# A change to a kernel

A Trainium2 kernel in raw Bass. Each change is traced through the code before it is run; then its result is given, and at the end why.

## The inputs

From the reference program:

~~~python
D_MODEL = 1024
BATCH = 1
SEQ = 512
DEPTH = 1
GDN_HEADS = 4
GDN_HEAD_DIM = 128
GDN_WIDTH = GDN_HEADS * GDN_HEAD_DIM
CONV_WIDTH = 4
GDN_CHUNK = 64
DSA_HEADS = 4
DSA_HEAD_DIM = 128
DSA_WIDTH = DSA_HEADS * DSA_HEAD_DIM
Q_RANK = 256
KV_RANK = 256
IDX_HEADS = 16
IDX_DIM = 64
IDX_TOPK_MAX = 256
Q_BLOCK = 128
REL_BUCKETS = 32
REL_MAX_DIST = 1024
PEER_HEADS = 8
PEER_KEYS = 128
PEER_EXPERTS = PEER_KEYS * PEER_KEYS
PEER_KEY_DIM = 256
PEER_TOPK = 16
PEER_BLOCK = 128
MIX_WIDTH = GDN_WIDTH + DSA_WIDTH
IN_SPLIT_SIZES = (GDN_WIDTH, GDN_WIDTH, GDN_WIDTH, GDN_WIDTH, GDN_HEADS, GDN_HEADS,
                  Q_RANK, KV_RANK, IDX_DIM, IDX_HEADS)
IN_WIDTH = sum(IN_SPLIT_SIZES)
EPS = 1e-6
F32 = jnp.float32
kernel_name = "hybrid_gdn_dsa_peer_block"
_drawn_inputs = setup_inputs
def setup_inputs(seed: int = 0) -> dict:
    key = jax.random.key(seed)
    ks = jax.random.split(key, 24)
    nrm = lambda k, shape, s: jax.random.normal(k, shape, F32) * s
    gain = lambda k, shape: 1.0 + 0.02 * jax.random.normal(k, shape, F32)
    dt = jnp.exp(jax.random.uniform(ks[4], (DEPTH, GDN_HEADS), F32, math.log(1e-3), math.log(1e-1)))
    return {
        "x": nrm(ks[0], (BATCH, SEQ, D_MODEL), 1.0),
        "ln1_g": gain(ks[1], (DEPTH, D_MODEL)),
        "w_in": nrm(ks[2], (DEPTH, D_MODEL, IN_WIDTH), D_MODEL ** -0.5),
        "conv_w": nrm(ks[3], (DEPTH, CONV_WIDTH, 3 * GDN_WIDTH), CONV_WIDTH ** -0.5),
        "a_log": jnp.log(jax.random.uniform(ks[5], (DEPTH, GDN_HEADS), F32, 1.0, 16.0)),
        "dt_bias": dt + jnp.log(-jnp.expm1(-dt)),
        "gdn_norm_g": gain(ks[6], (DEPTH, GDN_HEAD_DIM)),
        "q_norm_g": gain(ks[7], (DEPTH, Q_RANK)),
        "kv_norm_g": gain(ks[8], (DEPTH, KV_RANK)),
        "w_q_up": nrm(ks[9], (DEPTH, Q_RANK, DSA_WIDTH), Q_RANK ** -0.5),
        "w_qidx_up": nrm(ks[10], (DEPTH, Q_RANK, IDX_HEADS * IDX_DIM), Q_RANK ** -0.5),
        "w_kv_up": nrm(ks[11], (DEPTH, KV_RANK, 2 * DSA_WIDTH), KV_RANK ** -0.5),
        "idx_ln_g": gain(ks[12], (DEPTH, IDX_DIM)),
        "idx_ln_b": nrm(ks[13], (DEPTH, IDX_DIM), 0.02),
        "w_out": nrm(ks[14], (DEPTH, MIX_WIDTH, D_MODEL), MIX_WIDTH ** -0.5),
        "ln2_g": gain(ks[15], (DEPTH, D_MODEL)),
        "peer_w_query": nrm(ks[16], (DEPTH, D_MODEL, PEER_HEADS * PEER_KEY_DIM), D_MODEL ** -0.5),
        "peer_sub_keys_1": nrm(ks[17], (DEPTH, PEER_HEADS, PEER_KEYS, PEER_KEY_DIM // 2), (PEER_KEY_DIM // 2) ** -0.5),
        "peer_sub_keys_2": nrm(ks[18], (DEPTH, PEER_HEADS, PEER_KEYS, PEER_KEY_DIM // 2), (PEER_KEY_DIM // 2) ** -0.5),
        "peer_u": nrm(ks[19], (DEPTH, PEER_EXPERTS, D_MODEL), D_MODEL ** -0.5),
        "peer_v": nrm(ks[20], (DEPTH, PEER_EXPERTS, D_MODEL), PEER_HEADS ** -0.5),
        "rel_bias": nrm(ks[21], (REL_BUCKETS, DSA_HEADS), 0.5),
        "final_g": gain(ks[22], (D_MODEL,)),
    }
def setup_inputs(seed=0):
    import zlib
    import numpy as np
    out = dict(_drawn_inputs(seed))
    spreads = {}
    factors = {'gdn_norm_g': 21.178,
     'q_norm_g': 3.041,
     'kv_norm_g': 5.239,
     'idx_ln_g': 3.426,
     'idx_ln_b': 3.719,
     'final_g': 7.969,
     'ln2_g': 7.972}
    for name, (base, spread) in spreads.items():
        noise = np.random.default_rng([zlib.crc32(name.encode()), seed]).standard_normal(out[name].shape)
        drawn = base * np.exp(spread * noise) if base else spread * noise
        out[name] = __import__('jax').numpy.asarray(drawn.astype(out[name].dtype))
    for name, factor in factors.items():
        out[name] = (out[name] * factor).astype(out[name].dtype)
    return out
~~~

## The kernel

This version passes the check below. Parts that the changes do not touch are left out, as marked.

~~~python
from contextlib import ExitStack
import math
import numpy as np
import concourse.bass as bass
from concourse import mybir
F32 = mybir.dt.float32
F32R = mybir.dt.float32r
U32 = mybir.dt.uint32
BF16 = mybir.dt.bfloat16
F16 = mybir.dt.float16
GATE_SCALE = 2.0 ** 15
ACT = mybir.ActivationFunctionType
# ... lines 13 to 15 left out
T = 512
NB = T // P
D = 1024
DC = D // P
# ... lines 20 to 32 left out
PAD = CONV - 1
OWN = NB - 1
EARLY_DOTS = 104
DENSE = NB - 1
# ... lines 37 to 39 left out
NPROJ = 21
# ... lines 41 to 53 left out
def constants():
# ... lines 55 to 72 left out
    for level in range(LEVELS):
        w = 1 << level
        low = lambda r, c: (r // (2 * w) == c // (2 * w)) & (r // w % 2 == 1) & (c // w % 2 == 0)
        if level == 0:
            chunk[:, K_M0] = low(r, c)
        chunk[:, K_MT + level] = low(c, r)
# ... lines 79 to 94 left out
class Tables:
# ... lines 96 to 98 left out
        self.bank = [outer.enter_context(nc.psum_tensor(f"bank{i}", [P, T], F32)) for i in range(6)]
# ... lines 100 to 114 left out
    def per_block(self, k):
        return self.chunk(k).unsqueeze(1).to_broadcast([P, NB, CHUNK])
def blocks(ap):
    return ap.rearrange("p (b c) -> p b c", b=NB)
def in_stage(t, a, x, proj, conv, hi, lo, x_hi, x_lo, sq, spare, parts):
# ... lines 120 to 123 left out
    (gains_in, ones_in, rest_in, w_high, w_low, summed, stored, high, low, rough_high, rough_low, squared,
     paired, added, rooted, inverted, normed) = (t.sem("in_" + k) for k in (
         "gains_in", "ones_in", "rest_in", "w_high", "w_low", "summed", "stored", "high", "low", "rough_high",
# ... lines 127 to 132 left out
    slots = [proj[:, NPROJ - DC + c, PAD:PAD + T] for c in range(DC)]
# ... lines 134 to 138 left out
    bank = lambda i: t.bank[i % 4]
    with nc.Block() as block:
# ... lines 141 to 155 left out
        def _(act):
# ... lines 157 to 165 left out
            def highs(cs):
                for c in cs:
                    act.wait_ge(normed, c + 1)
                    f(hi[:, c, :], slots[c], ACT.Copy).then_inc(high, 1)
# ... lines 170 to 220 left out
        def _(dve):
# ... lines 222 to 228 left out
            def norms(cs):
                for c in cs:
                    stt(slots[c], x[:, c, :], weight(c), inv, ALU.mult, ALU.mult).then_inc(normed, 1)
# ... lines 232 to 278 left out
        def _(pool):
            for c in range(DC):
                pool.wait_ge(high, c + 1)
                nc.gpsimd.tensor_tensor(lo[:, c, :], slots[c], hi[:, c, :].bitcast(F32), ALU.subtract).then_inc(low, 1)
        @block.tensor
        def _(pe):
            mm = nc.tensor.matmul
            for i in range(NPROJ):
# ... lines 287 to 291 left out
                highs, lows, high_made, low_made = (x_hi, x_lo, rough_high, rough_low) if i < LEAD else (hi, lo, high, low)
# ... lines 293 to 321 left out
class Tail:
    OUT, LEAD, N = DC, 4, DC + 2 * PH
    def __init__(self, t, x, mix, hi, lo, x_hi, x_lo, qy, raw, whi, wlo, inv, w_out, w_query, u, u_hi, u_lo, ahead):
# ... lines 325 to 330 left out
        (self.w_high, self.w_low, self.w_low_first, self.summed, self.delta_high, self.delta_low, self.unit_low,
         self.out_stored, self.x_high, self.x_low, self.squared, self.acc, self.added, self.rooted, self.inverted,
         self.normed, self.high, self.low, self.q_stored) = (t.sem("tail_" + k) for k in (
             "w_high", "w_low", "w_low_first", "summed", "delta_high", "delta_low", "unit_low",
             "out_stored", "x_high", "x_low", "squared", "acc", "added", "rooted", "inverted",
             "normed", "high", "low", "q_stored"))
# ... lines 337 to 433 left out
    def gpsimd(self, pool):
# ... lines 435 to 443 left out
        for c in range(DC):
            pool.wait_ge(self.high, c + 1)
            tt(self.lo[:, c, :], self.y[:, c, :], self.hi[:, c, :].bitcast(F32), ALU.subtract).then_inc(self.low, 1)
    def products(self, pe, i, cs):
        mm, s, bank = self.t.nc.tensor.matmul, i % 2, self.bank(i)
        if cs[0] == 0:
            pe.wait_ge(self.w_low_first, i + 1)
        for c in cs:
# ... lines 452 to 454 left out
            elif i == 0 and c == H:
                pe.wait_ge(self.unit_low, NB * H)
# ... lines 457 to 461 left out
    def grouped(self, pe, i):
        mm, s, bank = self.t.nc.tensor.matmul, i % 2, self.bank(i)
        early = self.OUT <= i < self.OUT + self.LEAD
        high, low = (self.x_hi, self.x_lo) if early else (self.hi, self.lo)
# ... lines 466 to 480 left out
        for c in range(DC):
            if i == self.OUT:
                pe.wait_ge(self.x_low, c + 1)
            elif i == self.OUT + self.LEAD:
                pe.wait_ge(self.low, c + 1)
            last = mm(bank[:], self.whi[:, s, w[c]], low[:, c, :], start=False, stop=c == DC - 1)
# ... lines 487 to 496 left out
def mixer_stage(t, proj, conv, mix, hi, lo, qy, raw, front, tail, first_tiles, a_in):
# ... lines 498 to 521 left out
    units = [(b, h) for b in range(NB) for h in range(H)]
# ... lines 523 to 526 left out
    with ExitStack() as ctx:
# ... lines 528 to 530 left out
        ab = sb("ab", [P, NB, 8])
# ... lines 532 to 539 left out
        w_idx = sb("w_idx", [P, NB, IH])
# ... lines 541 to 543 left out
        HALF = NB * CHUNK
        half0, half1 = slice(0, HALF), slice(HALF, 2 * HALF)
        halves = (slice(0, CHUNK), slice(CHUNK, P))
        square = [slice(b * CHUNK, (b + 1) * CHUNK) for b in range(NB)]
# ... lines 548 to 583 left out
        def by_block(ap, width=P):
            return lambda h: ap.rearrange("p (b h) -> p b h", h=H)[:, :, h:h + 1].to_broadcast([P, NB, width])
        with nc.Block() as block:
# ... lines 587 to 611 left out
            def _(pool):
# ... lines 613 to 621 left out
                for b in range(1, NB):
# ... lines 623 to 628 left out
                def sum_bias(b):
                    S, o = (b + 1) * P, (NB - 1 - b) * P
# ... lines 631 to 653 left out
            def _(dve):
# ... lines 655 to 673 left out
                link(tt_(r3(xa), ab[:, :, 0:H], v[:, V_DTB:V_DTB + H].unsqueeze(1).to_broadcast([P, NB, H]), ALU.add))
# ... lines 675 to 691 left out
                tt_(r3(g_neg), r3(sp_), ea[:, 0:H].unsqueeze(1).to_broadcast([P, NB, H]), ALU.mult).then_inc(s["chain"], 1)
# ... lines 693 to 770 left out
                u4 = mt_u.rearrange("p h (b c) -> p h b c", b=NB)
# ... lines 772 to 787 left out
                def logits(u):
                    b, h = units[u]
                    S, o = (b + 1) * P, (NB - 1 - b) * P
# ... lines 791 to 969 left out
            def _(pe):
                mm, tr = nc.tensor.matmul, nc.tensor.transpose
                ident, ones = t.c(C_ID), t.c(C_ONES)
                for b in range(NB):
# ... lines 974 to 1001 left out
                def products(h):
# ... lines 1003 to 1005 left out
                    for src, bank in ((k, 1), (conv[:, 2 * H + h, :], 2)):
                        for b in range(NB):
# ... lines 1008 to 1011 left out
                    for b in range(NB):
# ... lines 1013 to 1076 left out
                for h in range(H):
# ... lines 1078 to 1086 left out
                    for b in range(NB):
# ... lines 1088 to 1127 left out
                for h in range(H):
# ... lines 1129 to 1135 left out
                    for b in range(NB):
# ... lines 1137 to 1140 left out
                    for b in range(NB):
# ... lines 1142 to 1227 left out
def value_layer(t, raw, v_d, gates_d, active_d, w_own, ahead, v_hi, v_lo, w, w_hi, w_lo, own, kept, x, last_d, out_d, small):
    nc = t.nc
    N = PK
    RING = 4
# ... lines 1232 to 1237 left out
    LATE = 4 * (SLOTS - EARLY_DOTS)
# ... lines 1239 to 1246 left out
    y = x[:].rearrange("p c t -> p (c t)").rearrange("p (b n) -> p b n", b=NB)
# ... lines 1248 to 1259 left out
    def sync(sp):
        def eight(i, z, head):
# ... lines 1262 to 1264 left out
            if not head:
                sp.dma_start(gate[z], gates_d[:, :, bass.ds(8 * u, 8), :]).then_inc(ld_g[z], 16)
            for k in range(4 if head else 0, 8):
# ... lines 1268 to 1289 left out
    def scalar(act):
        def eight(i, z, head):
            u = 2 * i + z
            for k in range(2 if head else 0, 8):
# ... lines 1294 to 1298 left out
        def gelus(u):
            if u == LATE // 8:
                act.wait_ge(dot, SLOTS)
                late = slice(EARLY_DOTS, SLOTS)
# ... lines 1303 to 1324 left out
    def gpsimd(pool):
        for k in range(RING, N):
            pool.wait_ge(added, k - RING + 1)
            ahead["gather"]([k])
            m = EARLY_DOTS + RING + (k - RING) // 4
# ... lines 1330 to 1333 left out
    def vector(dve, first_weights):
        def minus(out, a, high, done):
            nc.vector.tensor_tensor(out, a, high.bitcast(F32), ALU.subtract).then_inc(done, 1)
        def eight(i, z, head):
            u = 2 * i + z
            dve.wait_ge(ld_g[z], 16 * (i + 1))
            def own_rows(k):
                e, j, turn = 8 * u + k, k % 4, 2 * u + k // 4 + 1
                if k % 4 == 0 and not (isinstance(i, int) and 8 * u >= LATE):
                    r = 2 * z + k // 4
                    column = EARLY_DOTS + 2 * u + k // 4
                    dve.wait_ge(u_rows_in[r], 16 * (EARLY_DOTS // RING + i + 1))
# ... lines 1346 to 1349 left out
                if not (head and k == 0):
# ... lines 1351 to 1353 left out
            for k in range(8):
# ... lines 1355 to 1357 left out
                if not (head and k < 2):
# ... lines 1359 to 1365 left out
                if head and k == 1:
# ... lines 1367 to 1369 left out
                if not (head and k == 0):
                    own_rows(k)
        def weights(u):
            if u == LATE // 8 + 1:
                dve.wait_ge(late_gelu, 1)
                late = slice(EARLY_DOTS, SLOTS)
# ... lines 1376 to 1435 left out
def route_stage(t, x, qy, y, hi, lo, raw, front, back, u_hi, u_lo, u_d, gates_d, active_d, v_d, eidx, w_own, ahead, last_d, out_d):
    nc = t.nc
    N = PK
    BODY, BODIES = 16, (4, DENSE, 1)
    BRIDGE = 4
    START = (0, NB * BODY + BRIDGE, (NB + DENSE) * BODY + BRIDGE, NB * BODY)
    LAST = N - START[2]
    TOK = 8
    RING = 4
# ... lines 1445 to 1452 left out
    s = {n: t.sem("rt_" + n) for n in (
        "chain", "picked", "scores", "taken", "tops", "exps", "listed", "chosen", "turned", "slots_t", "slots",
        "iota", "hots", "hot", "placed", "moved", "gelu", "kept")}
    with ExitStack() as ctx:
# ... lines 1457 to 1491 left out
        def run(eng, step):
            for i in range(BODIES[0]):
                for j in range(BODY):
                    step(0, i, j, i == 0)
            for j in range(BRIDGE):
                step(3, 0, j, True)
            for j in range(BODY):
                step(1, 0, j, True)
            with eng.Fori(1, BODIES[1]) as i:
                for j in range(BODY):
# ... lines 1502 to 1504 left out
        def number(phase, i, j):
            return START[phase] + BODY * i + j
        def turn(phase, i, j):
            return START[phase] // 4 + BODY // 4 * i + j // 4
        def tokens(i):
            return slice(OWN * P, (OWN + 1) * P) if i == 0 else slice((i - 1) * P, i * P)
        def low_wait(eng, phase, i, j):
            if phase in (0, 3):
                eng.wait_ge(u_low, number(phase, i, j) + 1)
            else:
                eng.wait_ge(u_low_late, number(phase, i, j) + 1 - START[1])
        with nc.Block() as block:
            @block.sync
            def _(sp):
# ... lines 1519 to 1523 left out
                def four(i, late, base):
                    for par in range(4):
                        e = 4 * i + par
                        sp.wait_ge(u_low_late if late else u_low, e - 3 - base)
                        load(e, par)
                        store(e - 6, (par - 6) % 4)
                for e in range(4, 8):
                    sp.wait_ge(u_low, e - 3)
                    load(e, e % 4)
                    if e >= 6:
                        store(e - 6, e - 6)
                with sp.Fori(2, START[1] // 4 + 1) as i:
                    four(i, False, 0)
                with sp.Fori(START[1] // 4 + 1, N // 4) as i:
                    four(i, True, START[1])
                for par in range(2):
                    sp.wait_ge(sent[par], 16 * 2 * 2 * DENSE)
                sp.dma_start(ahead["gate"][0], gates_d[:, :, 0:8, :]).then_inc(ahead["g"][0], 16)
                for e in range(4):
                    sp.wait_ge(kept_a[e], 16)
                    sp.dma_start(ahead["act"][e], active_d[e]).then_inc(ahead["w"][e], 16)
                for e in range(4):
                    sp.wait_ge(u_low_late, N - START[1] - 3 + e)
                    sp.dma_start(raw[:, e, :], v_d[:, e, :]).then_inc(ahead["v"][e], 16)
                    store(N - 6 + e, (e - 6) % 4)
                for e in range(N - 2, N):
                    store(e, e % 4)
                then_sync(sp)
            @block.scalar
            def _(act):
                a = nc.scalar.activation
                def gelu(e, par, uses):
                    act.wait_ge(first, e + 1)
                    if uses is not None:
                        act.wait_ge(kept_a[par], 16 * uses)
                    a(act_s[:, par, :], t.bank[par % 2][:, 0:TD], ACT.Gelu).then_inc(active, 1)
                def send(i, j):
                    chunk, half = (j - 3) // 4, (j - 3) % 4
                    if half == 0:
                        act.wait_ge(s["moved"], 2 * (BODY * i + j + 1))
                    if half < 2:
                        rows = slice(half * PK // 2, (half + 1) * PK // 2)
                        act.dma_start(gates_d[:, bass.ds(4 * i + chunk, 1), rows, :],
                                      table[chunk % 2][:, rows, :]).then_inc(sent[chunk % 2], 16)
                def move(i, j, head):
                    at, chunk = BODY * i + j, j // 4
                    if j % 4 == 0 and not (head and chunk < 2):
                        act.wait_ge(sent[chunk % 2], 16 * 2 * (2 * i + chunk // 2))
                    for g in range(2):
                        act.wait_ge(s["placed"], 2 * at + g + 1)
                        col = j % 4 * TOK + 4 * g
                        a(table[chunk % 2][:, :, col:col + 4],
                          t.bank[2 + 2 * (j % 2) + g][:].rearrange("p (n e) -> p e n", n=4),
                          ACT.Copy, scale=1.0 / GATE_SCALE).then_inc(s["moved"], 1)
                def exponents(i):
                    act.wait_ge(s["tops"], i + 1)
                    a(soft[:], soft[:], ACT.Exp).then_inc(s["exps"], 1)
                def keep_slots(i, bank):
                    act.wait_ge(s["slots_t"], i)
                    cols = tokens(i)
                    for k in range(2):
                        a(slot[:, cols, k, :], bank[:, k * P:(k + 1) * P].unsqueeze(2).to_broadcast([P, P, 2]), ACT.Copy)
                    chosen = bank[:, 2 * P:3 * P]
                    a(piece[:, 0, cols, :], chosen.unsqueeze(2).to_broadcast([P, P, 2]), ACT.Copy, scale=GATE_SCALE)
                    a(gate[:, cols], chosen, ACT.Copy, scale=GATE_SCALE).then_inc(s["slots"], 1)
                def step(phase, i, j, head):
                    e = number(phase, i, j)
                    if phase == 0 and j == 0 and i:
                        act.wait_ge(s["scores"], PH * i)
                        a(qb, qy[:, :, tokens(i)], ACT.Copy).then_inc(s["picked"], 1)
                    fresh = head and phase == 0 and j < 2
                    if not fresh:
                        act.wait_ge(ld_u[j % 4], 16 * (turn(phase, i, j) + 1))
                        act.wait_ge(first, e - 1)
                        a(u_hi[:, j % 2, :], raw[:, j % 4, :], ACT.Copy).then_inc(u_high, 1)
                        old = not (head and phase == 0 and j < 6)
                        gelu(e - 2, (j - 2) % 4, turn(phase, i, j - 2) if old else None)
                    if phase == 0 and i and j == 1:
                        exponents(i - 1)
                    if phase == 0 and i >= 2 and j == 10:
# ... lines 1604 to 1610 stand in the diff
                            move(i, j - 2, head)
                        elif not head:
                            move(i - 1, BODY + j - 2, False)
                        if j >= 2 and not (head and j < 5):
                            send(i, j - 2)
                        elif j < 2 and not head:
                            send(i - 1, BODY + j - 2)
                    if phase == 2:
                        if j < 2:
                            move(BODIES[1] - 1, BODY + j - 2, False)
                        if 1 <= j < 3:
                            send(BODIES[1] - 1, BODY + j - 2)
                run(act, step)
                act.wait_ge(ahead["v"][0], 16)
                act.wait_ge(first, N - 1)
                then_split(act, 0, 0, 0)
                gelu(N - 2, 2, N // 4 - 1)
                then_follow(act, 0, 0)
                act.wait_ge(ahead["v"][1], 16)
                act.wait_ge(first, N)
                then_split(act, 1, 1, 1)
                gelu(N - 1, 3, N // 4 - 1)
                act.wait_ge(s["placed"], 2 * BODY * BODIES[1])
                act.wait_ge(dot, EARLY_DOTS)
                a(ahead["h_tok"], h_tok[:], ACT.Copy).then_inc(s["kept"], 1)
                a(gelu_own[:, 0:EARLY_DOTS], dots[:, 0:EARLY_DOTS], ACT.Gelu).then_inc(s["gelu"], 1)
                then_follow(act, 1, 1)
                then_scalar(act)
            @block.gpsimd
            def _(pool):
                def low(e):
                    pool.wait_ge(u_high, e + 1)
                    nc.gpsimd.tensor_tensor(u_lo[:, e % 2, :], raw[:, e % 4, :], u_hi[:, e % 2, :].bitcast(F32),
                                            ALU.subtract).then_inc(u_low, 1)
                gather = ahead["gather_u"]
                for e in range(2, BODY + 1):
                    low(e)
# ... lines 1648 to 1657 stand in the diff
                then_gpsimd(pool)
            @block.vector
            def _(dve):
                d = nc.vector
                links = [0]
                def link(ins):
                    links[0] += 1
                    ins.then_inc(s["chain"], 1)
                    dve.wait_ge(s["chain"], links[0])
                def low(e, j):
                    dve.wait_ge(u_high, e + 1)
                    d.tensor_tensor(u_lo[:, j % 2, :], raw[:, j % 4, :], u_hi[:, j % 2, :].bitcast(F32),
                                    ALU.subtract).then_inc(u_low_late, 1)
                def take_dot(k, r, landed):
                    dve.wait_ge(rows_in[r], landed)
                    if not (isinstance(k, int) and k == 0):
                        dve.wait_ge(dot, k)
                    d.scalar_tensor_tensor(waste[:], ring[:, r, :], 1.0, h_tok[:], ALU.mult, ALU.mult,
                                           accum_out=dots[:, bass.ds(k, 1)]).then_inc(dot, 1)
                def early_dot(k):
                    take_dot(k, k % RING, 16 * (k // RING + 1))
                def best_keys(i):
                    for h in range(PH):
                        u = PH * i + h
                        dve.wait_ge(s["scores"], u + 1)
                        sc = [t.bank[2 + h % 4][:, side * PK:(side + 1) * PK] for side in range(2)]
                        d.max(val[:, 0, h, 0:8], sc[0])
                        link(d.max(val[:, 1, h, 0:8], sc[1]))
                        for side in range(2):
                            d.max_index(num[:, side, h, 0:8], val[:, side, h, 0:8], sc[side])
                            ins = d.match_replace(work[:, side, :], val[:, side, h, 0:8], sc[side], TAKEN)
                        ins.then_inc(s["taken"], 1)
                        dve.wait_ge(s["taken"], u + 1)
                        d.max(val[:, 0, h, 8:16], work[:, 0, :])
                        link(d.max(val[:, 1, h, 8:16], work[:, 1, :]))
                        for side in range(2):
                            ins = d.max_index(num[:, side, h, 8:16], val[:, side, h, 8:16], work[:, side, :])
                        link(ins)
                        if i:
                            early_dot(DOTS[0] * (i - 1) + h)
                            if h == 1:
                                finish(i - 1)
                def best_pairs(i):
                    for at, (a0, a1, wide) in zip(STARTS_OF, CAND_ROWS):
                        n = a1 - a0
                        last = d.tensor_tensor(
                            cand[:, :, at:at + n * wide].rearrange("p h (a b) -> p h a b", a=n),
                            val[:, 0, :, a0:a1].unsqueeze(3).to_broadcast([P, PH, n, wide]),
                            val[:, 1, :, 0:wide].unsqueeze(2).to_broadcast([P, PH, n, wide]), ALU.add)
                    link(last)
                    for h in range(PH):
                        link(d.max(top[:, h, 0:8], cand[:, h, :]))
                        d.max_index(pos[:, h, 0:8], top[:, h, 0:8], cand[:, h, :])
                        link(d.match_replace(cwork[:], top[:, h, 0:8], cand[:, h, :], TAKEN))
                        link(d.max(top[:, h, 8:16], cwork[:]))
                        link(d.max_index(pos[:, h, 8:16], top[:, h, 8:16], cwork[:]))
                        if i and h % 2:
                            early_dot(DOTS[0] * (i - 1) + PH + h // 2)
                    d.tensor_tensor(soft[:], top[:], top[:, :, 0:1].to_broadcast([P, PH, PTOP]),
                                    ALU.subtract).then_inc(s["tops"], 1)
                def halve(ap, width):
                    link(d.tensor_tensor(ap[..., 0:width], ap[..., 0:width], ap[..., width:2 * width], ALU.add))
                def list_experts(i):
                    flat = lambda ap: ap.rearrange("p (k two) -> p k two", two=2).unsqueeze(1).to_broadcast(
                        [P, SLOTS, PTOP // 2, 2])
                    pairs_of = lambda ap: ap.unsqueeze(2).to_broadcast([P, SLOTS, PTOP // 2, 2])
                    per_head = lambda ap: ap.unsqueeze(2).to_broadcast([P, PH, PTOP, PTOP])
                    by_head = lambda ap: ap.rearrange("p (h k) a -> p h k a", h=PH)
                    d.tensor_copy(pos_two[:], pos[:].rearrange("p h k -> p (h k)").unsqueeze(2).to_broadcast([P, SLOTS, 2]))
                    link(d.tensor_copy(num_f[:], num[:]))
                    one = num_f[:, 0].rearrange("p h (m e) -> p h m e", e=2)
                    d.tensor_copy(second[:], num_f[:, 1])
                    d.tensor_tensor(step1[:, :, 1, :], one[:, :, :, 1], one[:, :, :, 0], ALU.subtract)
                    d.tensor_tensor(step1[:, :, 0, 1:], one[:, :, 1:, 0], one[:, :, :-1, 1], ALU.subtract)
                    d.tensor_copy(step1[:, :, 0, 0:1], one[:, :, 0, 0:1])
                    link(d.tensor_tensor(mask.rearrange("p n (k two) -> p n k two", two=2), pairs_of(pos_two[:]),
                                         flat(rows[:, 0, :]), ALU.is_ge))
                    d.tensor_tensor(by_head(prod[:, 0]), by_head(mask),
                                    per_head(step1[:].rearrange("p h e m -> p h (e m)")), ALU.mult)
                    link(d.tensor_tensor(prod[:, 1].rearrange("p n (k two) -> p n k two", two=2),
                                         mask.rearrange("p n (k two) -> p n k two", two=2), flat(rows[:, 1, :]), ALU.mult))
                    own_dot = lambda q: early_dot(DOTS[0] * (i - 1) + PH + PH // 2 + q) if i else None
                    own_dot(0)
                    both = prod.rearrange("p s n a -> p (s n) a")
                    halve(both, 8)
                    halve(both, 4)
                    own_dot(1)
                    if i >= 2:
                        dve.wait_ge(s["slots_t"], i - 1)
                    link(d.tensor_reduce(out[:, 0:2, :].rearrange("p s n -> p (s n)"), both[..., 0:4], AX.X, ALU.add))
                    link(d.tensor_tensor(col_two[:], pos_two[:], out[:, 1, :].unsqueeze(2).to_broadcast([P, SLOTS, 2]),
                                         ALU.subtract))
                    link(d.tensor_tensor(mask.rearrange("p n (k two) -> p n k two", two=2), pairs_of(col_two[:]),
                                         flat(iota[:]), ALU.is_equal))
                    own_dot(2)
                    link(d.tensor_tensor(by_head(prod[:, 0]), by_head(mask), per_head(second[:]), ALU.mult))
                    halve(prod[:, 0], 8)
                    halve(prod[:, 0], 4)
                    link(d.tensor_reduce(out[:, 2, :], prod[:, 0, :, 0:4], AX.X, ALU.add))
                    own_dot(3)
                    if i == 0:
                        d.scalar_tensor_tensor(eidx[:], out[:, 0, :], float(PK), out[:, 2, :],
                                               ALU.mult, ALU.add).then_inc(s["listed"], 1)
                def finish(i):
                    dve.wait_ge(s["exps"], i + 1)
                    link(d.tensor_reduce(total[:], soft[:], AX.X, ALU.add))
                    link(d.reciprocal(total[:], total[:]))
                    gates_out = out[:, 3, :] if i else gate_own[:]
                    d.tensor_tensor(gates_out.rearrange("p (h k) -> p h k", h=PH), soft[:],
                                    total[:].unsqueeze(2).to_broadcast([P, PH, PTOP]), ALU.mult).then_inc(s["chosen"], 1)
                def split_gates(i):
                    dve.wait_ge(s["slots"], i)
                    cols = tokens(i)
                    link(d.tensor_tensor(rest[:], gate[:, cols], piece[:, 0, cols, 0], ALU.subtract))
                    link(d.tensor_copy(piece[:, 1, cols, :], rest[:].unsqueeze(2).to_broadcast([P, P, 2])))
                def hots(i, j, head):
                    at = BODY * i + j
                    if not (head and j < 2):
                        dve.wait_ge(s["placed"], 2 * (at - 1))
                    pairs_of = lambda ap, n: ap.unsqueeze(2).to_broadcast([P, n, P // 2, 2])
                    row = row_of[:].rearrange("p (k two) -> p k two", two=2).unsqueeze(1).to_broadcast(
                        [P, 2 * TOK, P // 2, 2])
                    d.tensor_tensor(hot[:, j % 2].rearrange("p n s (k two) -> p (n s) k two", two=2), row,
                                    pairs_of(slot[:, bass.ds(at * TOK, TOK)].rearrange("p n s two -> p (n s) two"),
                                             2 * TOK), ALU.is_equal).then_inc(s["hots"], 1)
                    dve.wait_ge(s["hots"], at + 1)
                    for k in range(2):
                        last = d.tensor_tensor(
                            gated[:, j % 2, k].rearrange("p n (k two) -> p n k two", two=2),
                            hot[:, j % 2, :, 1, :].rearrange("p n (k two) -> p n k two", two=2),
                            pairs_of(piece[:, k, bass.ds(at * TOK, TOK), :], TOK), ALU.mult)
                    last.then_inc(s["hot"], 1)
                d.tensor_copy(iota[:], t.c(C_IOTA)[:, 0:PTOP])
                d.tensor_copy(row_of[:], t.c(C_IOTA))
                link(d.tensor_copy(rows[:].rearrange("p a b -> p (a b)"), t.vec[:, V_ROWS:V_ROWS + 2 * PTOP]))
                for i in range(NB):
                    if i == 1:
                        dve.wait_ge(s["turned"], 1)
                    best_keys(i)
                    best_pairs(i)
                    if i >= 2:
                        split_gates(i - 1)
                    list_experts(i)
                def step(phase, i, j, head):
                    if phase == 0:
# ... lines 1803 to 1809 stand in the diff
                        hots(i, j, head)
                    per, tiles = DOTS[phase], LAST if phase == 2 else BODY
                    for q in range(per * j // tiles, per * (j + 1) // tiles):
                        column = FIRST_DOT[phase] + per * i + q
                        landed = 16 * (FIRST_DOT[phase] // RING + per // RING * i + q // RING + 1)
                        take_dot(column, q % RING, landed)
                for j in range(BODY):
                    step(1, 0, j, True)
                with dve.Fori(1, BODIES[1]) as i:
                    for j in range(BODY):
                        step(1, i, j, False)
                for j in range(LAST):
                    if j == LAST - 2:
                        dve.wait_ge(s["placed"], 2 * BODY * BODIES[1])
                        then_clear(dve)
                    step(2, 0, j, True)
                def first_weights():
                    dve.wait_ge(s["kept"], 1)
                    dve.wait_ge(s["gelu"], 1)
                    link(d.tensor_tensor(w_own[:, 0:EARLY_DOTS], gelu_own[:, 0:EARLY_DOTS], gate_own[:, 0:EARLY_DOTS],
                                         ALU.mult))
                then_vector(dve, first_weights)
            @block.tensor
            def _(pe):
                mm = nc.tensor.matmul
                pe.wait_ge(keys_in, 16)
                def turn_slots(i, bank):
                    pe.wait_ge(s["chosen"], i + 1)
                    for k, row in enumerate((0, 2, 3)):
                        last = nc.tensor.transpose(bank[:, k * P:(k + 1) * P], out[:, row, :], t.c(C_ID))
                    last.then_inc(s["slots_t"], 1)
                def step(phase, i, j, head):
                    e = number(phase, i, j)
                    if phase == 0 and j < PH:
                        h = j
                        if j == 0 and i:
                            pe.wait_ge(s["picked"], i)
                        if not (head and h < 4):
                            pe.wait_ge(s["taken"], PH * i + h - 3)
                        if i == 3 and h == 1:
                            pe.wait_ge(s["slots"], 1)
                        for side in range(2):
                            k = 2 * h + side
                            last = mm(t.bank[2 + h % 4][:, side * PK:(side + 1) * PK],
                                      qb[:, k, :] if i else qy[:, k, tokens(0)],
                                      keys[:, k, :], start=True, stop=True)
                        last.then_inc(s["scores"], 1)
                    if phase == 0 and head and j == 2:
                        for c in range(DC):
                            last = nc.tensor.transpose(h_tok[:, c * P:(c + 1) * P],
                                                       y[:, c, OWN * P:(OWN + 1) * P], t.c(C_ID))
                        last.then_inc(s["turned"], 1)
                    pe.wait_ge(u_high, e + 1)
                    if not (head and phase == 0 and j < 2):
                        pe.wait_ge(active, e - 1)
                    bank = t.bank[j % 2][:, 0:TD]
                    chunk = [slice(c * P, (c + 1) * P) for c in range(DC)]
                    for c in range(DC):
                        mm(bank, u_hi[:, j % 2, chunk[c]], hi[:, c, 0:TD], start=c == 0, stop=False)
                        mm(bank, u_hi[:, j % 2, chunk[c]], lo[:, c, 0:TD], start=False, stop=False)
                    low_wait(pe, phase, i, j)
                    for c in range(DC):
                        last = mm(bank, u_lo[:, j % 2, chunk[c]], hi[:, c, 0:TD], start=False, stop=c == DC - 1)
                    last.then_inc(first, 1)
# ... lines 1874 to 1882 stand in the diff
                        if head and j == 0:
                            pe.wait_ge(s["slots"], NB - 2)
                        pe.wait_ge(s["hot"], at + 1)
                        for g in range(2):
                            if not (head and j < 2):
                                pe.wait_ge(s["moved"], 2 * at + g - 3)
                            for n in range(4):
                                tok = 4 * g + n
                                for k in range(2):
                                    last = mm(t.bank[2 + 2 * (j % 2) + g][:, n * P:(n + 1) * P],
                                              hot[:, j % 2, tok, 0, :], gated[:, j % 2, k, tok, :],
                                              start=k == 0, stop=k == 1)
                            last.then_inc(s["placed"], 1)
                run(pe, step)
                def free(bank):
                    if bank is t.bank[2]:
                        pe.wait_ge(s["moved"], 2 * BODY * BODIES[1])
                    elif bank is t.bank[0]:
                        pe.wait_ge(active, N)
                    elif bank is t.pair:
                        pe.wait_ge(s["kept"], 1)
                then_tensor(pe, free)
def peer_buffers(t, sb, qy, y, u_rows, v_rows, eidx):
    RING = 4
    ring = qy[:, 0:2 * RING, :].rearrange("p (r c) t -> p r (c t)", r=RING)
    rows_in = [t.sem(f"va_rows_in{i}") for i in range(RING)]
    u_ring = y[:].rearrange("p (r c) t -> p r (c t)", r=RING)
    u_rows_in = [t.sem(f"rt_rows_in{i}") for i in range(RING)]
    dot = t.sem("rt_dot")
    def gather_u(k):
        if k >= RING:
            t.nc.gpsimd.wait_ge(dot, k - RING + 1)
        t.nc.gpsimd.indirect_dma_start(
            out=u_ring[:, k % RING, :], out_offset=None, in_=u_rows,
            in_offset=bass.IndirectOffsetOnAxis(ap=eidx[:, k:k + 1], axis=0)).then_inc(u_rows_in[k % RING], 16)
    def gather(ks):
        for k in ks:
            t.nc.gpsimd.indirect_dma_start(
                out=ring[:, k % RING, :], out_offset=None, in_=v_rows,
                in_offset=bass.IndirectOffsetOnAxis(ap=eidx[:, k:k + 1], axis=0)).then_inc(rows_in[k % RING], 16)
    return {"v": [t.sem(f"va_v_loaded{i}") for i in range(4)], "w": [t.sem(f"va_w_loaded{i}") for i in range(4)],
            "g": [t.sem(f"va_gates_loaded{i}") for i in range(2)], "rows": rows_in, "ring": ring, "gather": gather,
            "u_ring": u_ring, "u_rows": u_rows_in, "dot": dot, "gather_u": gather_u,
            "h_tok": qy[:, 12:14, :].rearrange("p c t -> p (c t)"), "waste": sb("own_waste", [P, D], BF16),
            "dots": sb("own_dots", [P, PH * PTOP], F32), "gelu_own": sb("own_gelu", [P, PH * PTOP], F32),
            "gate_own": sb("own_gates", [P, PH * PTOP], F32)}
def build(nc, a):
    with ExitStack() as outer:
        t = Tables(nc, outer)
        def aligned(ctx, name, unit):
            short = -nc.sbuf_base % unit
            if short:
                ctx.enter_context(nc.sbuf_tensor(name, [P, short // 4], F32))
        aligned(outer, "stream_place", LINE)
        x = outer.enter_context(nc.sbuf_tensor("x_stream", [P, DC, T], F32))
        def twins(ctx, name, rows):
            at = nc.sbuf_base
            whole = ctx.enter_context(nc.sbuf_tensor(name, [P, rows, T], F32))
            return whole, nc.alloc_sbuf_tensor_at(name + "_parts", [P, rows, T], F32R, offset=at)
        (hi_rows, hi), (lo_rows, lo), (raw_rows, rough_hi), (front_rows, rough_lo) = (
            twins(outer, k, DC) for k in ("hi", "lo", "raw", "front"))
        qy, in_parts = twins(outer, "qy", 2 * PH)
        y = outer.enter_context(nc.sbuf_tensor("h2", [P, DC, T], F32))
        raw = raw_rows[:].rearrange("p (e c) t -> p e (c t)", e=4)
        front = front_rows[:].rearrange("p c t -> p (c t)")
        ahead = {"u": [nc.alloc_semaphore(name=f"rt_u_loaded{i}") for i in range(4)],
                 "keys": nc.alloc_semaphore(name="rt_keys"),
                 "u_high": nc.alloc_semaphore(name="rt_u_high"), "u_low": nc.alloc_semaphore(name="rt_u_low")}
        def first_tiles(sp):
            sp.dma_start(front[:, 0:2 * PH * P], a["keys"].rearrange("p a b -> p (a b)")).then_inc(ahead["keys"], 16)
            for e in range(4):
                sp.dma_start(raw[:, e, :], a["u"][e]).then_inc(ahead["u"][e], 16)
        with ExitStack() as inner:
            place = nc.sbuf_base
            proj = inner.enter_context(nc.sbuf_tensor("proj", [P, NPROJ + 1, PAD + T + 1], F32))
            u_parts = nc.alloc_sbuf_tensor_at("rt_u_parts", [P, 4, D], F32R, offset=place)
            u_hi, u_lo = u_parts[:, 0:2, :], u_parts[:, 2:4, :]
            aligned(inner, "conv_place", LINE)
            conv, conv_parts = twins(inner, "conv", QKV_T)
            in_stage(t, a, x, proj, conv, hi, lo, rough_hi, rough_lo, y, qy, in_parts)
            weights = proj[:, CQ0:CQ0 + 4, :].rearrange("p r t -> p (r t)")[:, 0:2 * D].rearrange("p (s n) -> p s n", s=2)
            w_parts = [conv_parts[:, k * H:(k + 1) * H, :].rearrange("p (s c) t -> p s (c t)", s=2) for k in (1, 2)]
# ... lines 1965 to 2023 left out
def kernel(**inputs):
# ... lines 2025 to 2029 left out
    a["out"] = nc.dram_tensor("out_dram", (NB, P, D), F32, kind="ExternalOutput").ap()
# ... lines 2031 to 2037 left out
~~~

## The check

Each version is built for the chip and then run in the instruction-level simulator with its race detector on. The run must end, and the outputs must be finite and agree with the reference within bounds. A version can fail by a data race, a semaphore race, a deadlock, NaN or inf, wrong values, a read of memory that it has not written, or a refusal by the build. The simulator fills memory that was never written with NaN and refuses most reads of bytes that still belong to an earlier tile.

## Change 1, to the kernel above

~~~diff
--- before.py
+++ after.py
@@ -1604,7 +1604,7 @@
                         keep_slots(i - 1, t.bank[3])
                     if phase == 1 and head and j == 1:
                         exponents(NB - 1)
-                    if phase == 1 and head and j == 4:
+                    if phase == 1 and head and j == 5:
                         keep_slots(NB - 1, t.bank[4])
                     if phase == 1:
                         if j >= 2:
@@ -1648,10 +1648,12 @@
                 pool.wait_ge(s["listed"], 1)
                 pool.wait_ge(s["turned"], 1)
                 gather(0)
-                for e in range(BODY + 1, START[1]):
+                for e in range(BODY + 1, START[1] - BRIDGE):
                     low(e)
                     gather(e - BODY)
-                for k in range(START[1] - BODY, EARLY_DOTS + RING):
+                for e in range(START[1] - BRIDGE, START[1]):
+                    low(e)
+                for k in range(START[1] - BRIDGE - BODY, EARLY_DOTS + RING):
                     gather(k)
                 pool.wait_ge(s["placed"], 2 * BODY * BODIES[1])
                 ahead["gather"](range(RING))
@@ -1803,7 +1805,7 @@
                         return
                     if phase == 1 and head and j == 2:
                         finish(NB - 1)
-                    if phase == 1 and head and j == 6:
+                    if phase == 1 and head and j == 8:
                         split_gates(NB - 1)
                     low(number(phase, i, j), j)
                     if phase == 1:
@@ -1874,9 +1876,10 @@
                     if phase == 0 and i >= 2 and j == 9:
                         pe.wait_ge(s["taken"], PH * i + 6)
                         turn_slots(i - 1, t.bank[3])
-                    if phase == 1 and head and j == 3:
-                        pe.wait_ge(s["moved"], 3)
+                    if phase == 1 and head and j == 4:
+                        pe.wait_ge(s["moved"], 7)
                         turn_slots(NB - 1, t.bank[4])
+                    if phase == 1 and head and j == 5:
                         pe.wait_ge(s["slots"], NB - 1)
                     if phase == 1:
                         at = BODY * i + j
~~~

### Trace

**Step 1. The hunks, in order.**
- Scalar `step`: `keep_slots(NB - 1, t.bank[4])` moves from j == 4 to j == 5 of phase 1's head body. It touches `slots_t`, `slots`, `slot`, `piece`, `gate` and bank 4.
- Pool: the loop of `low(e)` with `gather(e - BODY)` stops BRIDGE sooner, a loop of four bare `low(e)` follows, and the closing gathers start at a lower k. It touches `u_low`, `u_lo`, `u_ring`, `u_rows_in` and `dot`.
- Vector `step`: `split_gates(NB - 1)` moves from j == 6 to j == 8. It touches `slots`, `rest` and `piece[:, 1]`.
- Tensor `step`: `turn_slots(NB - 1, t.bank[4])` moves from j == 3 to j == 4, its wait goes from `moved` >= 3 to `moved` >= 7, and the wait `slots` >= NB - 1 moves to j == 5.

**Step 2. Constants.** NB is 4 (`bank[i]` is [P, T], T = 512, and the units use P = 128). BODY is 16, BRIDGE is 4, and START[1] = 4·16 + 4 = 68. `run` executes phase 0, then phase 3 (four steps), then `step(1, 0, j, True)` for j = 0..15. Phase 1's head step j therefore has e = 68 + j.

**Step 3. Is bank 4 free for the transposes at tensor step 4?** The placement products go to `t.bank[2 + 2 * (j % 2) + g]`. Tile 1 uses banks 4 and 5, tile 2 banks 2 and 3, tile 3 banks 4 and 5. At step 4 the last writer of bank 4 is tile 3 with g = 0. Its evacuation is move number 2·3 + 0 + 1 = 7. The value 7 is the right count for bank safety, as 3 was for tile 1 at step 3. No overwrite happens here. The tensor queue executes tile 3's products before it reaches this wait.

**Step 4. When does move 7 occur on the Scalar engine?** `moved` is incremented only in `move`. The scalar `step` calls `move(i, j - 2, head)` for phase 1 with j >= 2:
- step 2 moves tile 0, `moved` = 2;
- step 3 moves tile 1, `moved` = 4;
- step 4 moves tile 2, `moved` = 6;
- step 5 moves tile 3, `moved` = 7 and then 8.

Phases 0 and 3 call no `move`, so there is no offset from earlier.

**Step 5. What precedes `move` in scalar step 5?** The order in the text of `step` is the `u_hi` copy, `gelu`, the `exponents` and `keep_slots` conditions, and only then `if phase == 1: if j >= 2: move(...)`. With the change, step 5 meets `keep_slots(NB - 1, t.bank[4])` while `moved` is 6. It begins with `act.wait_ge(s["slots_t"], i)`, here `slots_t` >= 3.

**Step 6. Can `slots_t` be 3 without move 7?** `turn_slots` increments it once per call. Phase 0 calls it at j == 9 for i = 2 and i = 3, which gives 2. The third increment comes from `turn_slots(NB - 1, t.bank[4])`, which now stands behind `pe.wait_ge(s["moved"], 7)`. No other printed line increments `slots_t`. The tensor engine waits for `moved` 7, which the Scalar engine issues only after `keep_slots`, and `keep_slots` waits for `slots_t` 3, which the tensor engine gives only after that wait. The Trainium skill's architecture page says each engine has its own instruction stream and its PSUM page says the ScalarE queue is strict FIFO, so `move` cannot pass `keep_slots`.

**Step 7. Did the old placement close?** Tensor step 3 wanted `moved` 3. Scalar step 3 supplied it with tile 1's first move, and `keep_slots` came at scalar step 4, after it. The old order had one scalar step between the two. The new order needs the move of scalar step 5 before a wait in that same step, where the move comes later. The cycle is new.

**Step 8. Do both engines reach those waits?** Tensor step 4 first needs `u_high` for e = 72 (scalar step 4), and `u_low_late` from vector `low(72, 4)`. Vector `hots` for tile 4 needs `placed` >= 6, from tile 2. Scalar step 5 needs `first` >= 72, given by tensor tile e = 71 at step 3. Tensor tile 3 needs `moved` >= 2·3 - 3 = 3 for g = 0 and 4 for g = 1, and both exist after scalar step 3. `chosen` >= 4 comes from `finish(3)` at vector step 2, behind `exps` from scalar step 1. Both engines arrive and both stop.

**Step 9. The Pool hunk.** Before, e = 17..67 with gathers 1..51, then 52..107. Now e = 17..63 with gathers 1..47, then `low` 64..67, then 48..107. Every k from 0 to 107 still appears once, in order, with RING = 4. `gather_u(47)` waits for `dot` >= 44. The vector code in phase 0 issues 8 + 4 + 4 = 16 dots for each of i = 1, 2, 3, so 48 are reachable. The four bridge tiles now wait on no dot beyond that. `gather_u(48)` asks `dot` >= 45, also reachable.

**Step 10. The split at j == 8.** `split_gates(3)` writes `piece[:, 1]` for `tokens(3)`, columns 256 to 383. `hots` reads columns at·8, so body 0 reads 0 to 127 and column 256 is first read at tile 32, in body 2. The later split still precedes its reader on the vector queue, and `slots` >= 3 guards its inputs. It would be sound if reached, but `slots` 3 is issued by the blocked `keep_slots`.

**Step 11. Weighing.** The Pool and Vector moves are consistent. The Scalar and Tensor moves form a two-engine cycle: `moved` stays at 6 against 7 and `slots_t` at 2 against 3. It is met on every schedule, before any output is stored, and no race is seen ahead of it. The forecast is a deadlock in the sixth tile step of phase 1's head body.

Verdict before the run: it deadlocks (chance of passing: 2 in 100).

### Result

The version deadlocked.

~~~text
DeadlockException: Deadlock detected!
simulate(): machine quiescent with 15 timeline(s) still parked — deadlock:
  Core 0: PE waits for ACT, ACT waits for PE.
  The program has branches, so an instruction said to be still to come may never run.
  Core 0: PE is stuck at I-13341 (EventSemaphore, just before kernel.py:1841): rt_moved (Sem150) is 6 and must be >= 7. 
~~~

## Trying a fix

Step 6 found it: PE's stop on `rt_moved`, 6 against 7, is `pe.wait_ge(s["moved"], 7)`; ACT's half lies past the cut. The 7 protects bank 4, so scalar step 5 must reach `move` before `keep_slots`: moving the latter to step 6 supplies that order.

~~~diff
--- before.py
+++ after.py
@@ -1605,5 +1605,5 @@
                     if phase == 1 and head and j == 1:
                         exponents(NB - 1)
-                    if phase == 1 and head and j == 5:
+                    if phase == 1 and head and j == 6:
                         keep_slots(NB - 1, t.bank[4])
                     if phase == 1:
~~~

Scalar step 5 moves tile 3 and raises `moved` to 8, so tensor step 4 transposes. Scalar step 6 needs only `first` 73 and `slots_t` 3, both from tensor step 4; its `slots` 3 then frees tensor step 5 before tile 5 reuses bank 4, and vector step 8. The remaining risk is a fault hidden behind the deadlock, in the Pool reordering or a left-out line; it looks small. Chance of passing: 92 in 100.

The patched version passed the check.

The pass confirms that one later step for `keep_slots` breaks the cycle, and it holds in the simulator alone, as the patched version was not run on a chip. It is a cure: the wait for 7 stays. It gives up the keep at scalar step 5. The pass covers the Pool and Vector moves only together with it. "needs only `first` 73 and `slots_t` 3" is false: scalar step 6 also waits for `ld_u[2]` and `kept_a[0]` before it reaches `keep_slots`.

## Why change 1 failed

The deciding rule comes from the code: each engine's wait stands ahead of the increment that the other needs. Before the change, the move that the transposes waited for fell in scalar step 3, and `keep_slots` came after it, in scalar step 4. The Trainium skill's page on debugging hangs lists unsatisfiable semaphore waits as a cause, and each engine runs its own instruction stream, so a chip would hang too (not run).

The trace in hindsight. The forecast was right. Steps 4 to 6 decided it, and they hold.

Step 2's NB = 4 rests on P = 128, whose definition is left out; the reported counts do not depend on it. Step 9's count of 8 + 4 + 4 dots rests on PH = 8, whose definition is left out, and the numbering of those dots on `DOTS[0]`, also left out and taken as 16.

The first run stopped before it could settle the Vector move of step 10. The patched version keeps that move and the Pool hunk of step 9 unchanged and passes, so in the simulator both work together with the later `keep_slots`; neither was tested alone.

To carry over. When a wait count is raised, find the exact step that issues that increment on the other engine. Then check that no instruction ahead of that increment in that engine's stream, in the same step or an earlier one, waits for what the raised wait holds back, directly or through another engine.
